# A change to a kernel

A Trainium2 kernel in raw Bass. Each change is traced through the code before it is run; then its result is given, and at the end why.

## The inputs

From the reference program:

~~~python
D_MODEL = 1024
BATCH = 1
SEQ = 256
DEPTH = 2
HEAD_DIM = 64
NSA_HEADS = 8
NSA_GROUPS = 2
NSA_HPG = NSA_HEADS // NSA_GROUPS
CMP_LEN = 32
CMP_STRIDE = 16
CMP_HIDDEN = 256
SEL_BLK = 64
N_SEL = 16
WINDOW = 512
DSA_HEADS = 8
DSA_KV_RANK = 128
IDX_HEADS = 8
IDX_DIM = 64
DSA_TOPK = 256
DIFF_HEADS = 8
DIFF_DIM = 64
D_FF = 4 * D_MODEL
NUM_BUCKETS = 32
MAX_DISTANCE = 128
REL_HEADS = NSA_HEADS + DSA_HEADS
QBLK = 128
N_EVEN = (DEPTH + 1) // 2
N_ODD = DEPTH // 2
ALPHA = (2 * DEPTH) ** 0.25
BETA = (8 * DEPTH) ** -0.25
NEG_INF = -1e30
BIG = 1e9
EPS = 1e-5
NSA_Q = NSA_HEADS * HEAD_DIM
NSA_KV = 2 * NSA_GROUPS * HEAD_DIM
NSA_GATE = NSA_HEADS * 3
DSA_Q = DSA_HEADS * HEAD_DIM
EVEN_SIZES = (NSA_Q, NSA_KV, NSA_KV, NSA_KV, NSA_GATE, DSA_Q, DSA_KV_RANK, IDX_HEADS * IDX_DIM, IDX_DIM, IDX_HEADS)
EVEN_IN = sum(EVEN_SIZES)
EVEN_OUT = NSA_Q + DSA_HEADS * HEAD_DIM
ODD_IN = 3 * DIFF_HEADS * 2 * DIFF_DIM
ODD_OUT = DIFF_HEADS * 2 * DIFF_DIM
DEPTH_2 = 1
CONV_W = 5
def setup_inputs(seed=0):
    out = dict(first_inputs(seed))
    for name, value in second_inputs(seed + 1).items():
        if name != "x":
            out[name + "_2"] = value
    return out
def setup_inputs(seed=0):
    import zlib
    import numpy as np
    out = dict(_drawn_inputs(seed))
    spreads = {}
    factors = {'nsa_pe_k': 19.988,
     'dsa_kv_norm': 8.0,
     'diff_subln': 8.0,
     'dn_out_norm_2': 11.687,
     'q_norm_2': 27.356,
     'k_norm_2': 27.284,
     'norm_mix_post_2': 3.6,
     'norm_mlp_pre_2': 13.642,
     'norm_mlp_post_2': 51.804}
    for name, (base, spread) in spreads.items():
        noise = np.random.default_rng([zlib.crc32(name.encode()), seed]).standard_normal(out[name].shape)
        drawn = base * np.exp(spread * noise) if base else spread * noise
        out[name] = __import__('jax').numpy.asarray(drawn.astype(out[name].dtype))
    for name, factor in factors.items():
        out[name] = (out[name] * factor).astype(out[name].dtype)
    return out
~~~

## The kernel

This version passes the check below. Parts that the changes do not touch are left out, as marked.

~~~python
import math
from contextlib import ExitStack
from functools import partial
import numpy as np
import concourse.bass as bass
from concourse import mybir
F32 = mybir.dt.float32
F32R = mybir.dt.float32r
ALU = mybir.AluOpType
ACT = mybir.ActivationFunctionType
AX_X = mybir.AxisListType.X
ROOTS = "natural_log_exp_and_others"
P = 128
D = 1024
KT = D // P
SEQ = 256
QT = SEQ // P
DFF = 4 * D
# ... lines 19 to 37 left out
KW = SLOT // D
# ... lines 39 to 57 left out
    at = np.where(dist >= 0, t5_bucket(dist), NUM_BUCKETS)
# ... lines 59 to 92 left out
class Signal:
    def __init__(self, nc, ctx, engine):
        self.nc, self.ctx, self.engine = nc, ctx, engine
# ... lines 96 to 104 left out
    def up(self, *name):
        self.counts[self.on] += 1
        if name:
            self.also(*name)
        return self.sems[self.on], 1
    def also(self, *name):
        here = (self.sems[self.on], self.counts[self.on])
        assert self.counting or self.told[name][1] == here[1], name
        self.told[name] = here
    def at(self, *name):
        return self.told.get(name, (None, 1)) if self.counting else self.told[name]
# ... lines 116 to 122 left out
    def up(self, name):
        if name not in self.sems:
            self.sems[name] = self.ctx.enter_context(self.nc.semaphore(f"in_{name}"))
        self.counts[name] = self.counts.get(name, 0) + 1
        return self.sems[name], 16
    def at(self, name, times=1):
        return self.sems.get(name), 16 * times
# ... lines 130 to 158 left out
        self.at, self.top = 0, 0
# ... lines 160 to 187 left out
WEIGHTS = [
# ... lines 189 to 191 left out
    *[c_ for i in range(4) for c_ in cols_of("od_w_in", 0, i * CW, D + i * CW, 2 * D + i * CW)],
# ... lines 193 to 201 left out
def piece_shape(piece):
    name, _, kind, *at_n = piece
    return (P, KT, sum(at_n[1::2])) if kind == "cols" else (P, at_n[1], WIDTH.get(name, D))
# ... lines 205 to 213 left out
        at, n = at_n
        w = w[:, at * n:at * n + n, :]
    return np.ascontiguousarray(w).reshape(P, -1)
def program(nc, I, out):
    ctx = ExitStack()
    with ctx:
        mem = Memory(nc)
        pe, act, vec, pool = (Signal(nc, ctx, n) for n in ("tensor", "scalar", "vector", "gpsimd"))
# ... lines 222 to 227 left out
        eps6 = mem.take("eps6", 1)
# ... lines 229 to 240 left out
        x_tok = mem.take("x_tok", QT, D)
# ... lines 242 to 257 left out
        n_tok = mem.take("n_tok", QT, D)
        y_tmp = mem.take("y_tmp", QT, D)
        hT = mem.take("hT", KT, SEQ)
        bias = mem.take("bias", 16, SEQ)
        ln_at = mem.at
        ln_rows = mem.take("ln_rows", 2, D)
        gate_rows = mem.take("gate_rows", 2, D)
# ... lines 265 to 320 left out
        after = late_at + (6 + 2 * LEVELS) * P
# ... lines 322 to 324 left out
        meta_x = mem.take("meta_x", D, rows=META, at=after + 336)
# ... lines 326 to 445 left out
        def rsqrt(e, dst, src, scale, eps, *told):
            n = src.shape[0]
            e.activation(dst, src, ACT.Ln, bias=eps[0:n, 0:1], scale=scale).then_inc(*act.up())
# ... lines 449 to 459 left out
        IDLE = {"y0": (0, 10, 6), "m0": (0, 10, 6), "y1": (0, 10, 6), "b2": (12, 26, 6), "y2": (0, 7, 3)}
# ... lines 461 to 474 left out
        def ada_op(e, l, j, i):
# ... lines 476 to 483 left out
            else:
                e.wait_ge(*vec.at("ada_op", l, j, i - 1))
                e.scalar_tensor_tensor(acc, w_[:, k, :], c_, acc, ALU.mult, ALU.add).then_inc(*vec.up("ada_op", l, j, i))
            if k == 3:
                vec.also("ada", l, j, kc)
# ... lines 489 to 502 left out
        def ada_put(e, l, j):
# ... lines 504 to 506 left out
            if part in (2, 5):
                rows = gate_rows[:, part // 3, half_cols(half)]
                e.wait_ge(*landed.at(f"gate{part // 3}", l + 1))
                e.scalar_tensor_tensor(rows, b[:, :], 1.0, rows, ALU.add, ALU.add).then_inc(*vec.up("ada_put", n))
            else:
                which = {0: 0, 1: 1, 3: 2, 4: 3}[part]
                e.tensor_tensor(ada_cols[:, which, half * 4:half * 4 + 4], b[:, 0:4], col("ada_b", l * 48 + j * 4, 4),
                                ALU.add).then_inc(*vec.up("ada_put", n))
# ... lines 515 to 520 left out
        def modulation(e, sub, ln, *told):
            sh, sc = ada_cols[:, 2 * sub, :], ada_cols[:, 2 * sub + 1, :]
            e.wait_ge(*vec.now())
            e.tensor_scalar(mod_cols[:, 0, :], sc, 1.0, None, ALU.add).then_inc(*vec.up())
# ... lines 525 to 530 left out
            e.tensor_tensor(mod_cols[:, 1, :], mod_cols[:, 1, :], sh, ALU.add).then_inc(*vec.up())
# ... lines 532 to 535 left out
        def project(e, c, dst, n=2):
# ... lines 537 to 540 left out
            pe.also("used", c)
# ... lines 542 to 663 left out
        def pair_copy(e, dst, name, i0, scale=1.0):
# ... lines 665 to 672 left out
        def ev_scalar(e):
# ... lines 674 to 676 left out
            for i, (js, mine) in enumerate((((0, 2), range(0, 4)), ((1, 3), range(4, 6)))):
# ... lines 678 to 681 left out
                for k in mine:
                    e.activation(hT[:, k, :], hT[:, k, :], ACT.Identity, bias=ada_cols[:, 0, k:k + 1],
                                 scale=mod_cols[:, 0, k:k + 1]).then_inc(*act.up())
                act.also("h_mod", i)
# ... lines 686 to 766 left out
        def compress_vector(e):
            g_ = hid[:, 1, :]
            e.wait_ge(*act.at("gelu"))
            e.tensor_scalar(g_, g_, 1.0, None, ALU.add).then_inc(*vec.up())
# ... lines 771 to 774 left out
        def ev_vector(e):
# ... lines 776 to 778 left out
            e.memset(eps6, 1e-6).then_inc(*vec.up("ones"))
# ... lines 780 to 782 left out
            e.tensor_scalar(c_exp, c_exp, 1.0, None, ALU.add).then_inc(*vec.up())
# ... lines 784 to 791 left out
            for i in range(2):
# ... lines 793 to 796 left out
                e.tensor_scalar(mod_cols[:, 0, half], ada_cols[:, 1, half], 1.0, None, ALU.add).then_inc(*vec.up("mod", 0, i))
                if i:
                    e.wait_ge(*vec.at("mod", 0, i))
                    e.wait_ge(*landed.at("xT", 2))
                    for k in (6, 7):
                        c = e.tensor_scalar(hT[:, k, :], hT[:, k, :], mod_cols[:, 0, k:k + 1], ada_cols[:, 0, k:k + 1], ALU.mult, ALU.add)
# ... lines 803 to 817 left out
            for kv in range(2):
                pe_ = col("pe_v" if kv else "pe_k", 0, 16)
                for g in range(2):
                    even = raw[:, 2 * kv + g, :].rearrange("p (n l j) -> p l n j", l=8, j=2)[:, :, :, 0]
                    for hi in range(2):
                        c = e.tensor_tensor(blk[:, kv, 8 * hi:8 * hi + 8, g * NCMP:(g + 1) * NCMP], even[:, :, hi:hi + NCMP],
                                            pe_[:, 8 * hi:8 * hi + 8].unsqueeze(2).broadcast_to([P, 8, NCMP]), ALU.add)
# ... lines 825 to 831 left out
            for j in range(8):
                e.wait_ge(*act.at("index", j))
                for t, c in PARTS:
# ... lines 835 to 837 left out
                    else:
                        e.wait_ge(*vec.at("isc", j - 1, t))
                        e.scalar_tensor_tensor(isc[:, c], r_, iw[:, t, j:j + 1], isc[:, c], ALU.mult, ALU.add).then_inc(
# ... lines 841 to 850 left out
            e.tensor_scalar(gates, gates, 1.0, None, ALU.add).then_inc(*vec.up())
# ... lines 852 to 859 left out
            for par in range(2):
                e.wait_ge(*pe.at("cmp"))
                e.scalar_tensor_tensor(pc[:, par::2, 0:NCMP], ps.of(("cmp", par))[:, 0:SEQ].rearrange("p (a n) -> p a n", n=32)[:, :, 0:NCMP],
                                       1.0, bc[:, par::2, :], ALU.mult, ALU.add).then_inc(*vec.up("cmp", par))
# ... lines 864 to 871 left out
            e.tensor_reduce(cst[:, 1, :], z, AX_X, ALU.add).then_inc(*vec.up())
# ... lines 873 to 882 left out
        def compress_gpsimd(e):
# ... lines 884 to 887 left out
            e.tensor_scalar(g_, g_, 0.044715, 1.0, ALU.mult, ALU.add).then_inc(*pool.up())
# ... lines 889 to 892 left out
        def ev_gpsimd(e):
            pool.stage("ev")
            e.wait_ge(*landed.at("cols"))
            e.tensor_tensor(fold, ident[:, 0:30], ident[:, 32:62], ALU.add).then_inc(*pool.up())
            e.wait_ge(*pool.now())
            e.tensor_tensor(fold, fold, ident[:, 64:94], ALU.add).then_inc(*pool.up())
            e.wait_ge(*pool.now())
            e.tensor_tensor(fold, fold, ident[:, 96:126], ALU.add).then_inc(*pool.up("fold"))
# ... lines 901 to 913 left out
            e.wait_ge(*landed.at("bias", 2))
            e.tensor_copy(bc[:, 0:8, 0:first], bias[:, 0:8, P + CMP_LEN - 1::CMP_STRIDE]).then_inc(*pool.up())
            e.tensor_copy(bc[:, 8:16, :], bias[:, 0:8, CMP_LEN - 1::CMP_STRIDE][:, :, 0:NCMP]).then_inc(*pool.up("bc"))
# ... lines 917 to 931 left out
        def unit_logits_vector(e, u, bias0, bias1, slot_free):
# ... lines 933 to 936 left out
            e.tensor_tensor_reduce(z[:, 0:P], b[:, 0:P], bias0, -1.0, -REPLACED, ALU.add, ALU.min, st[:, 0:1]).then_inc(*vec.up())
            e.tensor_tensor_reduce(z[:, P:UC], b[:, P:UC], bias1, -1.0, -REPLACED, ALU.add, ALU.min, st[:, 1:2]).then_inc(
                *vec.up("z", u))
            vec.also("max", u)
        def unit_logits_scalar(e, u):
            z, st = z_of(u), st_of(u)
            e.wait_ge(*vec.at("max", u))
            for t, c in PARTS:
                x = e.activation(z[:, c], z[:, c], ACT.Exp, bias=st[:, t:t + 1], scale=-1.0, accum_out=st[:, 2 + t:3 + t])
# ... lines 946 to 990 left out
        def out_half(e, tag, c, src, t, half, last):
# ... lines 992 to 996 left out
        def out_tail(e, tag, cs, srcs, second=None, whole=True):
# ... lines 998 to 1000 left out
            for t in range(QT):
                for half, name in enumerate(("out_half", "out")):
                    if t or not whole:
                        m = out_half(e, tag, cs[0], srcs[0], t, half, False)
# ... lines 1005 to 1010 left out
                    out_half(e, tag, cs[1], srcs[1], t, half, True).then_inc(*pe.up(name, tag, t))
            pe.also("used", cs[1])
# ... lines 1013 to 1027 left out
        def two_values_tensor(e, d):
# ... lines 1029 to 1046 left out
            if branch:
                pe.also("heads", i)
                ps.give(("heads", i))
        def attention_tensor(e):
            for d in range(8):
# ... lines 1052 to 1058 left out
                elif d < 3:
# ... lines 1060 to 1064 left out
                    if d == 2:
                        pe.also("used", 7)
# ... lines 1067 to 1089 left out
            for step in range(2, 8 + 4):
# ... lines 1091 to 1110 left out
                if h >= 0:
# ... lines 1112 to 1119 left out
                    if h % 2:
                        pe.also(*pair)
# ... lines 1122 to 1184 left out
        def attention_vector(e):
# ... lines 1186 to 1202 left out
            def mask_bias(h):
                if h < 8:
                    if h >= 2:
                        e.wait_ge(*vec.at("z", DSA0 + h - 2))
                    e.tensor_tensor(dbias[:, h % 2, 0:P], bias[:, 8 + h, P:SEQ], taken[:, 0:P], ALU.add).then_inc(
# ... lines 1208 to 1213 left out
            for u in range(len(NSA)):
                h = NSA[u][0]
                unit_logits_vector(e, u, bias[:, h, P:SEQ], bias[:, h, :], slot_free(u, pe, "turn"))
                if u == 2:
                    e.wait_ge(*pool.at("isc"))
                    e.tensor_copy(taken, isc).then_inc(*vec.up("taken", -1, 0))
                    vec.also("taken", -1, 1)
# ... lines 1221 to 1269 left out
        def attention_gpsimd(e):
            def mask_bias(h):
                e.tensor_tensor(dbias[:, h % 2, P:UC], bias[:, 8 + h, :], taken[:, P:UC], ALU.add).then_inc(
# ... lines 1273 to 1290 left out
        def feature_puts(e, by, tag, t, i, dst, at, scale, shift, rows):
            e.wait_ge(*pe.at("T", tag, t, i))
            for k in range(4):
                kk = 4 * i + k
                src, o = ps.of(("T", tag, t, i))[:, k * P:k * P + rows], dst[:, kk, at:at + rows]
                if by is act:
                    if shift is None:
                        c = e.activation(o, src, ACT.Copy, scale=scale[:, kk:kk + 1])
                    else:
                        c = e.activation(o, src, ACT.Identity, bias=shift[:, kk:kk + 1], scale=scale[:, kk:kk + 1])
                elif shift is None:
                    c = e.tensor_scalar(o, src, scale[:, kk:kk + 1], None, ALU.mult)
                else:
                    c = e.tensor_scalar(o, src, scale[:, kk:kk + 1], shift[:, kk:kk + 1], ALU.mult, ALU.add)
# ... lines 1305 to 1307 left out
        def feature_high(e, by, tag, t, i, dst, halves_, at, rows=P):
# ... lines 1309 to 1311 left out
        def feature_low(e, tag, t, i, dst, halves_, at, rows=P):
# ... lines 1313 to 1328 left out
        def norm_scalar(e, tag, c0):
            g, b = mod_cols[:, 0, :], mod_cols[:, 1, :]
            for t in range(QT):
# ... lines 1332 to 1338 left out
                e.activation(n_tok[:, t, 512:D], y_tmp[:, t, 512:D], ACT.Identity, scale=rstd, bias=shift).then_inc(
# ... lines 1340 to 1348 left out
        def gate_half(e, tag, sub, t, half):
            cs = half_cols(half)
            y = y_tmp[:, t, cs]
            e.wait_ge(*pe.at("out" if half else "out_half", tag, t))
            e.tensor_tensor(y, ps.of((tag, t, half))[:, :], gate_rows[:, sub, cs], ALU.mult).then_inc(*vec.up("y", tag, t, half))
            if t and half and tag in ("y0", "m0"):
                vec.also("gate_read", sub)
        def add_half(e, tag, t, half, x_ready=None):
# ... lines 1357 to 1361 left out
            e.scalar_tensor_tensor(y, x_tok[:, t, cs], ALPHA, y, ALU.mult, ALU.add).then_inc(*vec.up())
            e.wait_ge(*vec.now())
            e.bn_stats(st[:, 6 * half:6 * half + 6], y).then_inc(*vec.up("half_stats", tag, t, half))
        def residual_half(e, tag, sub, t, half, x_ready=None):
# ... lines 1366 to 1400 left out
        def new_residual(e, tag, ln_uses, t):
# ... lines 1402 to 1407 left out
            e.tensor_tensor(x_, x_, ln_rows[:, 1, :], ALU.add).then_inc(*vec.up("x", tag, t))
# ... lines 1409 to 1417 left out
        def mlp_tensor(e, tag, base, between, behind, beside={}):
            u_of = lambda i: [(uH[:, i % US * KW + k, :], uL[:, i % US * KW + k, :]) for k in range(KW)]
            for step in range(N_UP + LAG):
                if step < N_UP:
# ... lines 1422 to 1431 left out
                    pe.also("up", tag, step)
# ... lines 1433 to 1435 left out
                if 0 <= i < N_UP - 2:
                    e.wait_ge(*vec.at("u", tag, i))
                    out_step(e, tag, down_at(base, i), u_of(i), i == 0)
                    pe.also("down", tag, i)
# ... lines 1440 to 1509 left out
        def diff_tensor(e):
# ... lines 1511 to 1521 left out
            for step in range(STEPS):
# ... lines 1523 to 1534 left out
                if 0 <= h < 8:
# ... lines 1536 to 1546 left out
                    if h % 2:
                        pe.also("pair_read", i)
# ... lines 1549 to 1626 left out
        def diff_vector(e):
# ... lines 1628 to 1646 left out
            e.tensor_reduce(lam_c[:, 0:2], lam_p.rearrange("p (a d) -> p a d", a=2), AX_X, ALU.add).then_inc(
# ... lines 1648 to 1652 left out
            e.tensor_scalar(lam_c[:, 2:3], lam_c[:, 2:3], -LAMBDA_INIT, None, ALU.add).then_inc(*vec.up("lam"))
# ... lines 1654 to 1656 left out
            for step in range(STEPS):
                h = step - 1
                if 0 <= h < 8:
# ... lines 1660 to 1668 left out
                    for t, c in PARTS:
                        x = e.scalar_tensor_tensor(za_[:, c], zb_[:, c], sb[:, 4 + t:5 + t], za_[:, c], ALU.mult, ALU.add)
                        x.then_inc(*(vec.up("p", ua) if t else vec.up()))
                if step < 8:
                    for mp in range(2):
                        h, u = step, D0 + 2 * step + mp
                        free = None if h < 2 else vec.at("p", u - NB - 1) if mp else pe.at("turn", u - NB)
                        unit_logits_vector(e, u, bias[:, 2 * h + mp, P:SEQ], bias[:, 2 * h + mp, :], free)
# ... lines 1677 to 1691 left out
        mem.at = after_cols
# ... lines 1693 to 1697 left out
        assert mem.at <= after_cols + 2 * QT * D
        two_at = mem.at = after_cols + 2 * QT * D
        u2T = mem.take("u2T", KT, L2)
        meta_n = mem.take("meta_n", D, rows=META)
# ... lines 1702 to 1709 left out
        mem.at = two_at
# ... lines 1711 to 1713 left out
        assert mem.at <= two_at + KT * L2 + D + 12 * (L2 + 4)
# ... lines 1715 to 1727 left out
        mem.at = phase_base + 4640
# ... lines 1729 to 1742 left out
        mem.at = after_cols
        n_end = mem.take("n_end", QT, D)
        h_end = mem.take("h_end", KT, SEQ)
        post_mlp = mem.take("post_mlp", D)
        st3 = mem.take("st3", QT, 16)
        relu_end = mem.take("relu_end", 2, 512)
        post_mix = mem.take("post_mix", D, at=after + 336)
# ... lines 1750 to 1758 left out
        def meta_norm_scalar(e):
# ... lines 1760 to 1762 left out
            rsqrt(e, rms[0:META, 1, 2:3], rms[0:META, 0, 2:3], 1.0 / D, eps6)
# ... lines 1764 to 1775 left out
        def two_norms_scalar(e):
            for t in range(QT):
# ... lines 1778 to 1784 left out
                e.activation(stats[:, t, 20:21], sums[:, 0:1], ACT.Identity, bias=eps6, scale=1.0 / D).then_inc(*act.up())
                e.wait_ge(*vec.at("x", "m1", t, 1))
                e.activation(n_tok[:, t, 512:D], x_tok[:, t, 512:D], ACT.Square, accum_out=sums[:, 1:2]).then_inc(*act.up())
                e.wait_ge(*act.now())
                rsqrt(e, rms[:, 1, t:t + 1], sums[:, 1:2], 1.0 / D, stats[:, t, 20:21], "rms", t)
# ... lines 1790 to 1801 left out
        def two_norms_vector(e):
            def first_norm(t):
# ... lines 1804 to 1812 left out
                for half in range(2):
                    cs = half_cols(half)
                    e.scalar_tensor_tensor(x_tok[:, t, cs], y[:, cs], rstd, ln_rows[:, 1, cs], ALU.mult, ALU.add).then_inc(
                        *vec.up("x", "m1", t, half))
                vec.also("x", "m1", t)
            def second_norm(t):
                e.wait_ge(*act.at("rms", t))
                e.tensor_scalar(n_tok[:, t, 512:D], x_tok[:, t, 512:D], rms[:, 1, t:t + 1], None, ALU.mult).then_inc(
# ... lines 1821 to 1835 left out
        def conv_product(e, c, i0):
# ... lines 1837 to 1844 left out
            pe.also("used", c)
        def rows_product(e, c, name):
# ... lines 1847 to 1851 left out
            pe.also("used", c)
# ... lines 1853 to 1871 left out
        def in_tensor(e, axial, ahead):
# ... lines 1873 to 1895 left out
            pe.also("used", IN2 + 6)
# ... lines 1897 to 1908 left out
        def norm_logs(e, g4):
            for i in range(4 * g4, 4 * g4 + 4):
                e.wait_ge(*pe.at("sums", i))
                e.activation(conv[:, i, 0:L2], ps.of(("sums", i))[:, 0:L2], ACT.Ln, bias=eps6[:, 0:1]).then_inc(*act.up("ln", i))
# ... lines 1913 to 1915 left out
        def in_scalar(e, axial, ahead):
# ... lines 1917 to 1949 left out
            e.activation(st2[:, :, 16:24], st2[:, :, 16:24], ACT.Ln, bias=ones[:, 0:1]).then_inc(*act.up("g_ln"))
# ... lines 1951 to 1972 left out
        def in_vector(e, axial, ahead):
            def taps(g4):
# ... lines 1975 to 1981 left out
                for j in range(1, 5):
                    for i in group:
                        e.wait_ge(*vec.at("tap", i, j - 1))
                        e.scalar_tensor_tensor(cT[:, i, :], conv[:, i, j:j + L2], tap(i, j), cT[:, i, :], ALU.mult, ALU.add).then_inc(
# ... lines 1986 to 2014 left out
            e.tensor_tensor(g_, g_, dtb_row.unsqueeze(1).broadcast_to([P, 3, 8]), ALU.add).then_inc(*vec.up())
# ... lines 2016 to 2020 left out
            e.tensor_scalar(tmp, tmp, 1.0, None, ALU.add).then_inc(*vec.up())
# ... lines 2022 to 2024 left out
            e.scalar_tensor_tensor(g_, g_, 0.0, tmp2, ALU.max, ALU.add).then_inc(*vec.up())
# ... lines 2026 to 2067 left out
        def by_half(b, rows, n, at=0, groups=4):
# ... lines 2069 to 2077 left out
        before = {(0, 0): (0, 2), (0, 1): (0, 0), (1, 1): (1, 2), (1, 0): (1, 1)}
# ... lines 2079 to 2262 left out
        def delta_vector(e, d, t, first):
# ... lines 2264 to 2289 left out
            vec.also("R", k)
# ... lines 2291 to 2297 left out
            vec.also("a", k)
# ... lines 2299 to 2308 left out
            vec.also("x0", k)
# ... lines 2310 to 2314 left out
            else:
                vec.also("xT", k, 0)
            yield
            for l in range(1, n_levels):
# ... lines 2319 to 2329 left out
                elif l == JOIN - 1:
# ... lines 2331 to 2333 left out
                    vec.also("xT", k, l)
# ... lines 2335 to 2340 left out
                else:
                    e.tensor_tensor(xs, xs, by_half(b, slice(0, C), N, 0, 8), ALU.subtract).then_inc(*vec.up("x", k, l))
                    vec.also("xT", k, l)
# ... lines 2344 to 2350 left out
            if real:
# ... lines 2352 to 2355 left out
                else:
                    e.tensor_tensor(o_acc[:, t, :], o_acc[:, t, :], b, ALU.add).then_inc(*vec.up("o_acc", k))
# ... lines 2358 to 2360 left out
            if real:
                for h in range(4):
                    e.scalar_tensor_tensor(S[:, h, :], S[:, h, :], e_last[:, h:h + 1], b[:, tok(h)], ALU.mult,
                                           ALU.add).then_inc(*vec.up())
                vec.also("s", k)
# ... lines 2366 to 2387 left out
        def axial_tensor(e):
# ... lines 2389 to 2404 left out
            for step in range(len(AXIAL) + 2):
                u = step - 2
                if u >= 0:
# ... lines 2408 to 2418 left out
                    if t == 1:
                        pe.also("heads2", pair)
# ... lines 2421 to 2443 left out
        def axial_scalar(e):
# ... lines 2445 to 2448 left out
            for t in range(3):
# ... lines 2450 to 2454 left out
                rsqrt(e, rst[0:r, 1, h0:10], rst[0:r, 0, h0:10], 1.0 / 64, eps6, "rot_root", t)
# ... lines 2456 to 2470 left out
            for step in range(len(AXIAL) + 2):
# ... lines 2472 to 2488 left out
                if u < len(AXIAL):
# ... lines 2490 to 2494 left out
                    for i in range(2):
                        h = 2 * pair + i
                        e.activation(z[:, i, :], ps.of(("alogits", u, i))[:, 0:L2], ACT.Exp, bias=st[:, i, 0:1],
# ... lines 2498 to 2502 left out
        def rotate_vector(e, t):
            r, h0 = TT_ROWS[t], 0 if t < 2 else 8
            e.wait_ge(*act.at("rot_square", t))
            e.tensor_reduce(rst[0:r, 0, h0:10], sqk[0:r, h0:10, :], AX_X, ALU.add).then_inc(*vec.up("rot_sum", t))
# ... lines 2507 to 2516 left out
        def rotate_gpsimd(e, t):
# ... lines 2518 to 2539 left out
            e.wait_ge(*pool.at("rot_in", t))
            e.tensor_tensor(tmp, hi_, sin, ALU.mult).then_inc(*pool.up())
            e.tensor_tensor(tmp2, lo_, sin, ALU.mult).then_inc(*pool.up("rot_sin", t))
            if t:
                e.wait_ge(*pe.at("akT", t - 1))
            e.tensor_tensor(o_lo, lo_, cos, ALU.mult).then_inc(*pool.up())
            e.tensor_tensor(o_hi, hi_, cos, ALU.mult).then_inc(*pool.up("rot_cos", t))
            e.wait_ge(*pool.at("rot_cos", t))
            e.tensor_tensor(o_lo, o_lo, tmp, ALU.subtract).then_inc(*pool.up())
            e.tensor_tensor(o_hi, o_hi, tmp2, ALU.add).then_inc(*pool.up("rot", t))
        def axial_vector(e):
            for t in range(3):
                if t == 0:
                    rotate_vector(e, t)
                yield
                yield
                yield
                if t < 2:
                    rotate_vector(e, t + 1)
                yield
                yield
            for step in range(len(AXIAL) + 2):
                u = step - 2
                if u >= 0:
                    if u % 2:
                        head_out_vector(e, 4 + u // 2, ("heads2", u // 2), "axial")
                    yield
                u = step - 1
                if 0 <= u < len(AXIAL):
                    yield
                u = step
                if u < len(AXIAL):
                    pair, t = AXIAL[u]
                    st = ast[u % 2]
                    for i in range(2):
                        e.wait_ge(*pe.at("alogits", u, i))
                        e.tensor_reduce(st[:, i, 0:1], ps.of(("alogits", u, i))[:, 0:L2], AX_X, ALU.max, negate=True).then_inc(*vec.up())
                    e.wait_ge(*vec.now())
                    if u < 2:
                        e.wait_ge(*pool.at("q_scale", t))
                    e.tensor_tensor(st[:, :, 0:1], st[:, :, 0:1], q_scale[:, t, 2 * pair:2 * pair + 2].unsqueeze(2), ALU.mult).then_inc(
                        *vec.up("amax", u))
                    for i in range(2):
                        e.wait_ge(*act.at("ae", u, i))
                        e.reciprocal(st[:, i, 2:3], st[:, i, 1:2]).then_inc(*vec.up("arecip", u, i))
                    yield
        osq = buf[0, 0]["qk"]
        END_PUTS = ((act, act), (vec, vec))
        def end_tensor(e):
            out_begin(e, "y2")
            for n, i in enumerate((2, 3)):
                e.wait_ge(*vec.at("o", "axial", 2 * i + 1))
                out_step(e, "y2", OUT2 + n, heads_of(i), n == 0)
            for t in range(QT):
                b = ps.take(e, ("dn", t), vec, "dn", t)
                e.wait_ge(*vec.at("dn_gated", t))
                for h in range(4):
                    m = e.transpose(b[:, tok(h)], o_acc[:, t, tok(h)], ident)
                m.then_inc(*pe.up("dn", t))
            e.wait_ge(*vec.at("dn", 0))
            e.wait_ge(*vec.at("dn", 1))
            out_tail(e, "y2", (OUT2 + 2, OUT2 + 3), (heads_of(0), heads_of(1)))
            for t in range(QT):
                for half in range(2):
                    ps.give(("y2", t, half))
            for t in range(QT):
                keep_running(e, IDLE["y2"][t], "y2", t)
                for i in range(2):
                    b = ps.take(e, ("T", "y2", t, i), END_PUTS[t][i], "h_put", "y2", t, i)
                    e.wait_ge(*vec.at("post", "y2", t, i))
                    for k in range(4):
                        m = e.transpose(b[:, tok(k)], x_tok[:, t, (4 * i + k) * P:(4 * i + k + 1) * P], ident)
                    m.then_inc(*pe.up("T", "y2", t, i))
            keep_running(e, IDLE["y2"][QT], "y2", QT)
            mlp_tensor(e, "m2", MLP2, {}, "y2")
        def dn_group(t):
            return slice(None), slice(0, 4), tok(t)
        def post_norm_scalar(e, tag, t, beside=()):
            st = st3[:, t, :]
            for half in range(2):
# ... lines 2620 to 2630 stand in the diff
            else:
                e.activation(st[:, 3:4], st[:, 3:4], ACT.Exp, scale=-0.5, bias=st[:, 10:11]).then_inc(*act.up("post_root", tag, t))
        def mlp_length_scalar(e):
            for t in range(QT):
                st = st3[:, t, :]
                e.wait_ge(*vec.at("post", "y2", t, 1))
                e.activation(n_end[:, t, :], x_tok[:, t, :], ACT.Square, accum_out=st[:, 8:9]).then_inc(*act.up())
                e.wait_ge(*act.now())
                e.activation(st[:, 9:10], st[:, 8:9], ACT.Ln, bias=eps6[:, 0:1], scale=1.0 / D).then_inc(*act.up())
                e.wait_ge(*act.now())
                e.activation(st[:, 10:11], st[:, 9:10], ACT.Copy, scale=-1.0).then_inc(*act.up())
                e.activation(st[:, 11:12], st[:, 9:10], ACT.Exp, scale=-2.0).then_inc(*act.up())
                e.wait_ge(*act.now())
                e.activation(st[:, 11:12], st[:, 11:12], ACT.Copy, scale=1.0 / D).then_inc(*act.up("mlp_length", t))
        def end_scalar(e):
            mlp_pre = col("mlp_pre", 0, KT)
            for t in range(QT):
                e.wait_ge(*vec.at("dn_sum", t))
                rsqrt(e, st2[:, t, 4:8], st2[:, t, 0:4], 1.0 / P, eps6, "dn_root", t)
            round_weights(e, OUT2 + 2)
            for t in range(QT):
                e.wait_ge(*pe.at("dn", t))
                e.activation(oH[dn_group(t)], ps.of(("dn", t))[:, :].rearrange("p (a b) -> p a b", a=4), ACT.Copy,
                             scale=col("dn_norm")).then_inc(*act.up("dn_high", t))
            round_weights(e, OUT2 + 3)
            round_weights(e, MLP2)
            for t in range(QT):
                post_norm_scalar(e, "y2", t, [partial(feature_puts, e, act, "y2", 0, 0, h_end, 0, mlp_pre, None, P)] if t else ())
            feature_high(e, act, "y2", 0, 0, h_end, x_split, 0)
            feature_puts(e, act, "y2", 0, 1, h_end, 0, mlp_pre, None, P)
            feature_high(e, act, "y2", 0, 1, h_end, x_split, 0)
            for i in range(2):
                feature_high(e, vec, "y2", 1, i, h_end, x_split, P)
            round_weights(e, MLP2 + 1)
            mlp_scalar(e, "m2", MLP2, relu_end, {4: mlp_length_scalar})
            for t in range(QT):
                post_norm_scalar(e, "m2", t)
        def post_norm_vector(e, tag, which, t):
            st = st3[:, t, :]
# ... lines 2670 to 2687 stand in the diff
                s0, s1 = st2[:, t, 0:4], st2[:, t, 4:8]
                e.wait_ge(*vec.now())
                e.tensor_tensor(osq, o4, o4, ALU.mult).then_inc(*vec.up())
                e.wait_ge(*vec.now())
                e.tensor_reduce(s0, osq, AX_X, ALU.add).then_inc(*vec.up("dn_sum", t))
                e.wait_ge(*act.at("dn_root", t))
                e.tensor_tensor(o4, o4, s1.unsqueeze(2).broadcast_to([P, 4, P]), ALU.mult).then_inc(*vec.up())
                e.wait_ge(*vec.now())
                e.tensor_tensor(o_acc[:, t, :], o_acc[:, t, :], z_tok[:, t, :], ALU.mult).then_inc(*vec.up("dn_gated", t))
            lower_weights(e, OUT2 + 2)
            for t in range(QT):
                e.wait_ge(*act.at("dn_high", t))
                e.scalar_tensor_tensor(oL[dn_group(t)], ps.of(("dn", t))[:, :].rearrange("p (a b) -> p a b", a=4), col("dn_norm"),
                                       oH[dn_group(t)].bitcast(F32), ALU.mult, ALU.subtract).then_inc(*vec.up("dn", t))
            lower_weights(e, OUT2 + 3)
            lower_weights(e, MLP2)
            for t in range(QT):
                post_norm_vector(e, "y2", 0, t)
            for i in range(2):
                feature_puts(e, vec, "y2", 1, i, h_end, P, col("mlp_pre", 0, KT), None, P)
            for i in range(2):
                for t in range(QT):
                    feature_low(e, "y2", t, i, h_end, x_split, t * P)
            lower_weights(e, MLP2 + 1)
            mlp_vector(e, "m2", MLP2, relu_end, {})
            for t in range(QT):
                post_norm_vector(e, "m2", 1, t)
        def tensor(e):
            pe.stage("ev")
            ev_tensor(e)
            attention_tensor(e)
            norm_tensor(e, "y0")
            pe.stage("mlp0")
            mlp_tensor(e, "m0", MLP0, BETWEEN0, "y0")
            norm_tensor(e, "m0")
            pe.stage("od")
            diff_tensor(e)
            norm_tensor(e, "y1")
            pe.stage("mlp1")
            mlp_tensor(e, "m1", MLP1, BETWEEN1, "y1", {13: meta_tensor})
            pe.stage("two")
            axial, ahead = axial_tensor(e), delta_tensor(e, 0, 0, True)
            in_tensor(e, axial, ahead)
            pe.stage("delta")
            beside_axial(lambda *chunk: delta_tensor(e, *chunk), axial, ahead)
            pe.stage("end")
            end_tensor(e)
        def scalar(e):
            e.preload_act_table_set(ROOTS)
            ev_scalar(e)
            attention_scalar(e)
            norm_scalar(e, "y0", MLP0)
            e.wait_ge(*act.now())
            act.stage("mlp0")
            mlp_scalar(e, "m0", MLP0, relu_tmp)
            norm_scalar(e, "m0", OD)
            e.wait_ge(*act.now())
            act.stage("od")
            diff_scalar(e)
            norm_scalar(e, "y1", MLP1)
            e.wait_ge(*act.now())
            act.stage("mlp1")
            mlp_scalar(e, "m1", MLP1, relu_tmp, {12: meta_norm_scalar, 14: meta_puts_scalar, 16: meta_high_scalar})
            two_norms_scalar(e)
            e.wait_ge(*act.now())
            act.stage("two")
            axial, ahead = axial_scalar(e), delta_scalar(e, 0, 0, True)
            in_scalar(e, axial, ahead)
            e.wait_ge(*act.now())
            act.stage("delta")
            beside_axial(lambda *chunk: delta_scalar(e, *chunk), axial, ahead)
            e.wait_ge(*act.now())
            act.stage("end")
            end_scalar(e)
        def vector(e):
            ev_vector(e)
            attention_vector(e)
            modulation(e, 1, 0, "mod", 1)
            norm_vector(e, "y0", 0, landed.at("x_tok", QT), MLP0)
            e.wait_ge(*vec.now())
# ... lines 2768 to 2808 left out
        def mixer_loads(e):
            e.dma_start(bias, I["bias_by_distance"][:, :, :]).then_inc(*landed.up("bias"))
            e.dma_start(ukT, I["ukT"][:, :, :]).then_inc(*landed.up("bias"))
# ... lines 2812 to 2871 left out
        for engine in (tensor, scalar, vector, gpsimd, sync):
# ... lines 2873 to 2905 left out
def kernel(**inputs):
# ... lines 2907 to 2912 left out
    out = nc.dram_tensor("out", (1, SEQ, D), F32, kind="ExternalOutput").ap()
# ... lines 2914 to 2916 left out
~~~

## The check

Each version is built for the chip and then run in the instruction-level simulator with its race detector on. The run must end, and the outputs must be finite and agree with the reference within bounds. A version can fail by a data race, a semaphore race, a deadlock, NaN or inf, wrong values, a read of memory that it has not written, or a refusal by the build. The simulator fills memory that was never written with NaN and refuses most reads of bytes that still belong to an earlier tile.

## Change 1, to the kernel above

~~~diff
--- before.py
+++ after.py
@@ -2620,11 +2620,14 @@
                 e.wait_ge(*pe.at("out" if half else "out_half", tag, t))
                 c = e.activation(relu_end[:, half, :], ps.of((tag, t, half))[:, :], ACT.Square, accum_out=st[:, half:half + 1])
                 c.then_inc(*act.up("post_sq", tag, t, half))
+                if half == 0:
+                    scale = 1.0 / D if tag == "y2" else st[:, 11:12]
+                    e.wait_ge(*act.at("post_sq", tag, t, 0))
+                    e.activation(st[:, 2:3], st[:, 0:1], ACT.Identity, bias=eps6[:, 0:1], scale=scale).then_inc(*act.up())
             for work in beside:
                 work()
-            e.wait_ge(*vec.at("post_sum", tag, t))
-            scale = 1.0 / D if tag == "y2" else st[:, 11:12]
-            e.activation(st[:, 3:4], st[:, 2:3], ACT.Ln, bias=eps6[:, 0:1], scale=scale).then_inc(*act.up())
+            e.wait_ge(*act.at("post_sq", tag, t, 1))
+            e.activation(st[:, 3:4], st[:, 1:2], ACT.Ln, bias=st[:, 2:3], scale=scale).then_inc(*act.up())
             e.wait_ge(*act.now())
             if tag == "y2":
                 e.activation(st[:, 3:4], st[:, 3:4], ACT.Exp, scale=-0.5).then_inc(*act.up("post_root", tag, t))
@@ -2670,18 +2673,16 @@
             e.wait_ge(*landed.at("post", which + 1))
             for half in range(2):
                 cs = half_cols(half)
-                e.wait_ge(*act.at("post_sq", tag, t, half))
+                e.wait_ge(*pe.at("out" if half else "out_half", tag, t))
                 e.tensor_tensor(n_end[:, t, cs], ps.of((tag, t, half))[:, :], post[which][:, cs], ALU.mult).then_inc(
                     *vec.up("gained", tag, t, half))
-            e.tensor_scalar(st[:, 2:3], st[:, 0:1], st[:, 1:2], None, ALU.add).then_inc(*vec.up("post_sum", tag, t))
-            for half in range(2):
-                vec.also("y", tag, t, half)
             e.wait_ge(*act.at("post_root", tag, t))
             for half in range(2):
                 cs = half_cols(half)
                 e.wait_ge(*vec.at("gained", tag, t, half))
                 e.scalar_tensor_tensor(x_tok[:, t, cs], n_end[:, t, cs], st[:, 3:4], x_tok[:, t, cs], ALU.mult, ALU.add).then_inc(
                     *vec.up("post", tag, t, half))
+                vec.also("y", tag, t, half)
         def end_vector(e):
             for t in range(QT):
                 o4 = o_acc[:, t, :].rearrange("p (h c) -> p h c", h=4)
~~~

### Trace

1. The diff, hunk by hunk.
- Hunk 1, `post_norm_scalar`: after the half-0 Square, a new ScalarE Identity writes `st[:, 2:3]` from `st[:, 0:1]`, behind a wait on `act.at("post_sq", tag, t, 0)`. The wait on `vec.at("post_sum")` becomes a wait on `act.at("post_sq", tag, t, 1)`. The Ln now reads `st[:, 1:2]` with `bias=st[:, 2:3]`. `scale` moves into the loop.
- Hunk 2, `post_norm_vector`: the gain multiply, which reads `ps.of((tag, t, half))`, waits on `pe.at("out"/"out_half")` instead of `act.at("post_sq")`. The `post_sum` add is removed. `vec.also("y", tag, t, half)` moves to after each "post" instruction.

2. Arithmetic. With s0 = `st[:, 0:1]` and s1 = `st[:, 1:2]`, the old Ln took scale·(s0+s1)+eps. The new Identity gives scale·s0+eps, and the Ln takes scale·s1 + (scale·s0+eps). The two expressions are equal up to fp32 rounding. For "y2" scale is 1/1024. For "m2" it is the pointer `st[:, 11:12]`. The variable is set at half 0, so it is bound when the Ln is traced. The Trainium skill page "ScalarE: Activation LUTs" states that scale and bias may be immediates or per-partition pointer operands, and that identity sits in every table set. The new operands are [128,1] fp32 columns in SBUF. Values and legality hold.

3. ScalarE against itself. Is the Identity's read of s0 ordered after the accumulator write? The wait `act.at("post_sq", tag, t, 0)` stands directly before it, so yes. Is the Ln's bias read ordered after the Identity? The increments run: Square 0 gives count n, Identity n+1, Square 1 n+2. The Ln waits for n+2, which needs all three increments, the Identity's included. `beside` work comes after these and only raises the count further. That read is closed.

4. `st[:, 11:12]` for "m2". Its last writer is the Copy carrying `act.up("mlp_length", t)`, hooked into `mlp_scalar` at key 4. The new reader comes later on ScalarE and follows a wait on a higher act count ("post_sq", "m2", t, 0), which covers that write. The overwrite of `st[:, 2:3]` in "m2" follows the "y2" Ln that read it, and `e.wait_ge(*act.now())` after that Ln orders the two. VectorE no longer touches `st[:, 0:3]`.

5. The PSUM tile `(tag, t, half)`. TensorE writes it, and `out_tail` ends each tile with `.then_inc(*pe.up(name, tag, t))`, where name is "out_half" for half 0 and "out" for half 1. Two engines read it whole:
- ScalarE: `e.activation(relu_end[:, half, :], ps.of((tag, t, half))[:, :], ACT.Square, ...)`
- VectorE: `e.tensor_tensor(n_end[:, t, cs], ps.of((tag, t, half))[:, :], post[which][:, cs], ALU.mult)`
The output `relu_end[:, half, :]` has 512 fp32 columns, so the read spans 2 KiB per partition, one whole bank. Before the change VectorE waited on "post_sq", so its read began only after ScalarE's read had completed.

6. Does anything still keep the two reads apart? Trip "y2", t=0, half 0. ScalarE waits on `pe.at("out_half", "y2", 0)`. VectorE waits on `landed.at("post", 1)`, a DMA count, then on the same `pe.at("out_half", "y2", 0)`. VectorE's earlier waits on ScalarE in `end_vector` are `dn_root`, `dn_high` and whatever `lower_weights` holds. Those bodies are left out, but in ScalarE's program `round_weights(e, MLP2)` precedes `post_norm_scalar`, and `lower_weights(e, MLP2)` precedes `post_norm_vector` in the passing code. In the other direction, ScalarE's Square cannot wait on "gained": the line before it is the pe wait, and the "post_sum" wait is gone. One increment releases both engines onto the same bank and all four quadrants. Half 1 repeats this on `pe.at("out", "y2", 0)`.

7. Middle trip, "y2", t=1. VectorE has waited on `act.at("post_root", "y2", 0)`, which covers ScalarE's t=0 work only. ScalarE's two Squares for t=1 come after that count. ScalarE runs `beside` (which waits on "T", itself behind "post" of t=0) only after those Squares. Both engines are again gated by "out_half"/"out" of t=1 and by nothing between them. Last trips, "m2" t=0 and t=1: the same two functions run with `which=1` and the same pair of waits. That makes eight tiles read by both engines with no order between the reads.

8. Is read against read a fault? The Trainium skill page "PSUM — Partial Sum Buffer" states that any two different engines accessing one bank and quadrant at once raise `PSUM_COLLISION`, a ScalarE read with a VectorE read included, and that colliding readers mostly get wrong data. The hardware does not arbitrate between them. The removed "post_sq" wait was the semaphore guard for this bank, so the suspicion follows through to a bank conflict.

9. The moved name "y". It used to carry the count of the `post_sum` add, which followed both "gained" reads and both "post_sq" waits. It now carries the count of "post" for that half, which follows `act.at("post_root")` and "gained". Both readers of the bank have therefore finished, so reuse of the bank by TensorE remains ordered.

10. Can the later "y" deadlock? "post" of (t, half) needs "gained", "post_root" and, behind them, TensorE's "out" for t. In `end_tensor` all of `out_tail` for "y2" is issued before `ps.give(("y2", t, half))` and before any later `ps.take`. A take that waits on "y" thus comes after the matmuls that "y" depends on. The transposes for t=0 wait on "post" of t=0, which does not need ScalarE's `beside` work of t=1. If the t=0 take needed the "y" of a t=1 bank, there would be a chain: "post" t=1 needs "post_root" t=1, which comes after `beside`, which waits on "T" t=0. The old "y" for t=1 needed, of ScalarE's work on t=1, only the Squares, which come before `beside`. Which bank `ps.take` hands to ("T", "y2", 0, 0) is decided in lines left out, as are `keep_running` and `out_begin`.

11. `relu_end[:, half, :]` is written twice across t by ScalarE, with `act.now()` waits between the trips. The name "post_sum" loses both its increment and its one printed wait, so no wait dangles. No memory is added.

12. Weighing. The arithmetic is unchanged and the new ScalarE chain is ordered. The possible cycle of step 10 depends on unprinted bank assignment and is only possible. The unordered ScalarE and VectorE reads of one PSUM bank are visible in the printed lines, exist on every schedule, and first occur at ("y2", 0, 0), before the transposes where a cycle could form. The forecast is a data race in the form of a PSUM bank conflict.

Verdict before the run: it fails with a data race (chance of passing: 7 in 100).

### Result

The version failed with a data race.

~~~text
PsumBankConflict: PSUM bank conflict (core 0): Activation READ(bank3) and the earlier DVE READ(bank3) both use PSUM bank 3, partitions 0-31, and nothing orders them: the earlier instruction is DVE instruction #1164 and engine Activation is only synchronized with DVE instructions through #1162.
Prior Instruction I-12285 : DVE TensorTensor wait:S[tensor_end]>=5 out=[dt.float32@n_end_217_set:[[2048, 128], [1, 512]]] in=[dt.float32@bank3_set:[[512, 128], [1, 512]], dt.float32@post_mix_222_set:[[1024, 128], [1, 512]]] op=AluOpType.mult  update:S[vector_end]++1
Current Instruction I-9844 : ACT Activation wait:S[tensor_end]>=5 out=[dt.float32@relu_end_221_set:[[1024, 128], [1, 512]], dt.float32@st3_220_set:[[32, 128], [1, 1]]] in=[dt.float32@bank3_set:[[512, 128], [1, 512]], 0, 1, 0] func=ActivationFunctionType.Square  update:S[scalar_end]++1
~~~

## Trying a fix

Steps 5, 6 and 8 found this: both `tensor_end>=5` waits release the Square I-9844 and gain multiply I-12285 onto bank3; Activation knows DVE only through #1162, not #1164. Restore the `post_sq` wait. Publishing "y" at "gained" also removes step 10's possible cycle.

~~~diff
--- before.py
+++ after.py
@@ -2674,7 +2674,8 @@
             for half in range(2):
                 cs = half_cols(half)
-                e.wait_ge(*pe.at("out" if half else "out_half", tag, t))
+                e.wait_ge(*act.at("post_sq", tag, t, half))
                 e.tensor_tensor(n_end[:, t, cs], ps.of((tag, t, half))[:, :], post[which][:, cs], ALU.mult).then_inc(
                     *vec.up("gained", tag, t, half))
+                vec.also("y", tag, t, half)
             e.wait_ge(*act.at("post_root", tag, t))
             for half in range(2):
@@ -2683,5 +2684,4 @@
                 e.scalar_tensor_tensor(x_tok[:, t, cs], n_end[:, t, cs], st[:, 3:4], x_tok[:, t, cs], ALU.mult, ALU.add).then_inc(
                     *vec.up("post", tag, t, half))
-                vec.also("y", tag, t, half)
         def end_vector(e):
             for t in range(QT):
~~~

Each VectorE bank read now follows the ScalarE read of that half, for both tags and both trips. Because "gained" then follows both reads, its count may release the bank, without needing `post_root`. The statistics stay wholly on ScalarE. The remaining risk is an ordering that left-out lines drew from the removed `post_sum` wait; the printed waits on "post" and "T" make that unlikely. Chance of passing: 90 in 100.

The patched version passed the check.

The run confirms the patch in the simulator; it was not run on a chip. The restored `post_sq` wait cures the fault. It gives up one part of the change: the gain multiply no longer starts on TensorE's count, beside the Square. The `post_sum` add stays removed. No run tested the move of "y" alone, so neither the need for it nor the cycle of step 10, which rests on the left-out `ps.take`, is proven.

## Why change 1 failed

The rule comes from the message and from the Trainium skill page "PSUM — Partial Sum Buffer", which agree: two engines may not access one bank and quadrant unordered, read against read included. Before the change, `e.wait_ge(*act.at("post_sq", tag, t, half))` protected the bank, because VectorE's multiply began only after ScalarE's Square had completed.

On a chip the result would be harmed when the reads overlap: the page reports `PSUM_COLLISION`, status 1004 and mostly wrong data for colliding readers.

The trace in hindsight. Steps 6 and 8 decided it and hold. Step 6 rested partly on the left-out `lower_weights` and `round_weights`; the message confirms that no wait ordered this pair. Step 10 left a cycle through "y" open on the left-out `ps.take`. The runs do not settle it, because the race was reported first and the patched version moves "y" behind "gained", which needs, of ScalarE's work on the same t, only work ahead of `beside`. The patched version keeps the Identity and Ln chain and passes, consistent with steps 2 to 4 in the simulator.

To carry over. When a change drops or moves a wait that ordered two engines on a PSUM bank, as here from the other reader to the producing matmul, check whether some chain of waits still orders their accesses to the same bank and quadrant; two reads collide as well.
